# A change to a kernel

A Trainium2 kernel in raw Bass. Each change is traced through the code before it is run; then its result is given, and at the end why.

## The inputs

From the reference program:

~~~python
D_MODEL = 1024
BATCH = 1
SEQ = 512
DEPTH = 2
GRID_W = 64
CTX_LEN = 256
EPS = 1e-6
ROPE_BASE = 10000.0
QBLK = 128
GQA_HEADS = 4
GQA_KV_HEADS = 2
GQA_GROUP = GQA_HEADS // GQA_KV_HEADS
GQA_DIM = 64
NA_HEADS = 4
NA_DIM = 64
NA_WIN_ROWS = 8
NA_WIN_COLS = 16
DIFF_HEADS = 4
DIFF_QK_DIM = 32
DIFF_V_DIM = 64
MLA_HEADS = 4
MLA_NOPE = 64
MLA_ROPE = 32
MLA_V = 64
MLA_Q_LORA = 192
MLA_KV_LORA = 128
MIX_WIDTH = GQA_HEADS * GQA_DIM + NA_HEADS * NA_DIM + DIFF_HEADS * DIFF_V_DIM + MLA_HEADS * MLA_V
IN_SPLITS = (
    GQA_HEADS * GQA_DIM, GQA_KV_HEADS * GQA_DIM, GQA_KV_HEADS * GQA_DIM,
    NA_HEADS * NA_DIM, NA_HEADS * NA_DIM, NA_HEADS * NA_DIM,
    DIFF_HEADS * 2 * DIFF_QK_DIM, DIFF_HEADS * 2 * DIFF_QK_DIM, DIFF_HEADS * DIFF_V_DIM,
    MLA_Q_LORA, MLA_KV_LORA, MLA_ROPE,
)
IN_COLS = sum(IN_SPLITS)
N_EXPERTS = 16
MOE_GROUPS = 4
EXPERTS_PER_GROUP = N_EXPERTS // MOE_GROUPS
MOE_TOPK_GROUPS = 1
MOE_TOPK = 2
D_EXPERT = 256
D_SHARED = 256
~~~

The reference program's inputs, by name, type and shape:

~~~text
x: float32 [1, 512, 1024]
c: float32 [1, 1024]
ctx: float32 [1, 256, 1024]
c_ctx: float32 [1024]
w_mod: float32 [2, 1024, 6144]
b_mod: float32 [2, 6144]
norm_mix: float32 [2, 1024]
norm_ffn: float32 [2, 1024]
w_in: float32 [2, 1024, 2400]
w_out: float32 [2, 1024, 1024]
gqa_q_norm: float32 [2, 64]
gqa_k_norm: float32 [2, 64]
na_rel_bias: float32 [2, 4, 15, 31]
diff_lq1: float32 [2, 32]
diff_lk1: float32 [2, 32]
diff_lq2: float32 [2, 32]
diff_lk2: float32 [2, 32]
diff_subln: float32 [2, 64]
mla_q_norm: float32 [2, 192]
mla_w_q_up: float32 [2, 192, 384]
mla_kv_norm: float32 [2, 128]
mla_w_kv_up: float32 [2, 128, 512]
router_w: float32 [1024, 16]
router_b: float32 [16]
moe_w_gate: float32 [2, 16, 1024, 256]
moe_w_up: float32 [2, 16, 1024, 256]
moe_w_down: float32 [2, 16, 256, 1024]
shared_w_gate: float32 [2, 1024, 256]
shared_w_up: float32 [2, 1024, 256]
shared_w_down: float32 [2, 256, 1024]
final_norm: float32 [1024]
~~~

## The kernel

This version passes the check below. Parts that the changes do not touch are left out, as marked.

~~~python
import math
from contextlib import ExitStack
import numpy as np
import concourse.bass as bass
from concourse import mybir
ALU = mybir.AluOpType
ACT = mybir.ActivationFunctionType
AX = mybir.AxisListType
F32 = mybir.dt.float32
BF16 = mybir.dt.bfloat16
I32 = mybir.dt.int32
U32 = mybir.dt.uint32
P = 128
D = 1024
DEPTH = 2
SEQ = 512
CTX = 256
NTOK = SEQ + CTX
T = NTOK // P
TL = SEQ // P
TC = CTX // P
KT = D // P
GRID_W = 64
GRID_H = SEQ // GRID_W
EPS = 1e-6
IN_COLS = 2400
MCH = 512
NMCH = 6 * D // MCH
NE = 16
NG = 4
DE = 256
BIG = 1e30
TOPK = 2
NBK = [-(-((TOPK * n + NE * (P - 1)) // P) // 2) * 2 for n in (NTOK, SEQ)]
HEADS = 20
NO_ROW = 4096
PANELS = [[(2048, 352)], [(1024, 256), (1792, 256)], [(0, 512)], [(1280, 512)], [(512, 512)]]
PANEL_W = [sum(w for _, w in runs) for runs in PANELS]
PANEL_SLOT = [1, 0, 1, 0, 1]
NTU = 4 * T
NB_UNITS = [[("k", 0, 0, 512), ("k", 1, 0, 512), ("q", 0, 0, 512), ("k", 0, 512, 768), ("q", 1, 0, 512), ("k", 1, 512, 768),
             ("q", 0, 512, 768), ("q", 1, 512, 768)],
            [("k", 0, 0, 512), ("k", 1, 0, 512), ("q", 0, 0, 512), ("k", 0, 512, 768), ("q", 1, 0, 512), ("k", 1, 512, 768)]]
NB_AHEAD = 2
NB_IN_STEP = {0: [2], 1: [3], 2: [4], 3: [5], 4: [6], 5: [7]}
NB_FOR = {0: 4, 1: 6}
UNITS = [NTU + len(units) for units in NB_UNITS]
UNIT0 = [0, UNITS[0], sum(UNITS)]
LAGS = [[("kv", 8), ("lor", 7), ("mq", 9), ("g", 15), ("d", 20)], [("q", 7), ("mk", 8)]]
def rounds_of(l):
    out = []
    for u in range(NTU + 4):
        for half in range(2):
            for kind, lag in LAGS[half]:
                if 0 <= u - lag < T and not (l and u - lag >= TL and kind in ("q", "mq")):
                    out.append((u, half, kind, u - lag))
    return out
ROUNDS = [rounds_of(l) for l in range(DEPTH)]
ROUND0 = [0, len(ROUNDS[0]), len(ROUNDS[0]) + len(ROUNDS[1])]
ROUND_NO = [{(kind, j): n for n, (_, _, kind, j) in enumerate(rounds)} for rounds in ROUNDS]
ROUND_V = [sum(kind == "q" for _, _, kind, _ in rounds) for rounds in ROUNDS]
ROUND_S = [len(rounds) - v for rounds, v in zip(ROUNDS, ROUND_V)]
# ... lines 63 to 69 stand in the diff
STEPS = [("d", 0), ("g", 0), ("d", 1), ("n", 0), ("d", 2), ("m", 0), ("d", 3), ("n", 1), ("g", 1), ("m", 1)]
NS = len(STEPS)
FIRST_PRODUCT = [sum(1 if kind == "d" else 2 for kind, _ in STEPS[:k]) for k in range(NS + 1)]
# ... lines 73 to 84 stand in the diff
    parts, at = [], {}
    width = 0
    def add(name, a):
        nonlocal width
        a = np.asarray(a, np.float32).reshape(P, -1)
        at[name] = (width, width + a.shape[1])
        parts.append(a)
        width += a.shape[1]
    p = np.arange(P)
    add("ident", np.eye(P))
    add("ones", np.ones((P, P)))
    add("before", p[:, None] < p[None, :])
    for rot, heads in ((64, "64"), (32, "32")):
        half = rot // 2
        freqs = (np.float32(10000.0) ** (-np.arange(0, half, 2, dtype=np.float32) / np.float32(half))).astype(np.float32)
        cos = np.ones((NTOK, rot), np.float32)
        sin = np.zeros((NTOK, rot), np.float32)
        tok = np.arange(SEQ)
        for a, place in enumerate((tok // GRID_W, tok % GRID_W)):
            ang = place.astype(np.float32)[:, None] * freqs
            n = freqs.size
            o = a * half
            cos[:SEQ, o:o + n] = cos[:SEQ, o + n:o + 2 * n] = np.cos(ang)
            sin[:SEQ, o:o + n] = -np.sin(ang)
            sin[:SEQ, o + n:o + 2 * n] = np.sin(ang)
        add("cos" + heads, cos.reshape(T, P, rot).transpose(1, 0, 2))
        add("sin" + heads, sin.reshape(T, P, rot).transpose(1, 0, 2))
    col = p % GRID_W
    lo = np.clip(col - 8, 0, GRID_W - 16)[:, None]
    keys = np.arange(GRID_W)[None, :]
    add("window", np.where((keys >= lo) & (keys < lo + 16), 0.0, -BIG))
    add("expert", np.broadcast_to(np.arange(NE), (P, NE)))
    add("group_of", np.broadcast_to(np.arange(NE) // (NE // NG), (P, NE)))
    add("mean64", (p[:, None] // 64 == np.arange(2)[None, :]) / 64.0)
    add("block", np.broadcast_to(np.arange(NBK[0] + 1), (P, NBK[0] + 1)))
    add("place", np.broadcast_to(p, (P, P)))
    add("tile_start", np.broadcast_to(P * np.arange(T), (P, T)))
    for l, n in enumerate((NTOK, SEQ)):
        row = np.arange(TOPK)[None, None, :] * n + np.arange(n // P)[None, :, None] * P + p[:, None, None]
        add(f"pair_row{l}", row - NO_ROW)
    return np.concatenate(parts, 1), at
def span(start, size):
    return slice(start, start + size) if isinstance(start, int) else bass.ds(start, size)
class Count:
    def __init__(self, eng, sem, start):
        self.eng, self.sem, self.start, self.n = eng, sem, start, 0
    def done(self, ins):
        ins.then_inc(self.sem, 1)
        self.n += 1
        return self
    def sync(self):
        self.eng.wait_ge(self.sem, self.start + self.n)
def program(nc, A, out):
    table, at = constants()
    cst_d = nc.inline_tensor(table, name="shape_constants").ap()
    dram = lambda n, s, d=F32: nc.dram_tensor(n, s, d, kind="Internal").ap()
    x_in = [A["tokens"]] + [dram(f"x_in{l}", (NTOK, D)) for l in range(1, DEPTH)]
    x_mix = [dram(f"x_mix{l}", ((NTOK, SEQ)[l], D)) for l in range(DEPTH)]
    h2_d = [dram(f"h2_{l}", ((NTOK, SEQ)[l], D)) for l in range(DEPTH)]
    y_d = [dram(f"y{l}", (TOPK * n, D)) for l, n in enumerate((NTOK, SEQ))]
    REL_ROW = DEPTH * P
    REL_COPY = (4 * 15 + 2) * REL_ROW
    rel_d = dram("rel_padded", (1, REL_COPY))
    rel_copies = dram("rel_copies", (GRID_W, REL_COPY))
    mod_d = [dram(f"mod{l}", (2, 6 * D)) for l in range(DEPTH)]
    with ExitStack() as ctx:
        sb = lambda n, s, d=F32: ctx.enter_context(nc.sbuf_tensor(n, s, d))
        pb = lambda n, s: ctx.enter_context(nc.psum_tensor(n, s, F32))
        sem = lambda n: ctx.enter_context(nc.semaphore(n))
        cst = sb("cst", [P, table.shape[1]])
        C = lambda n: cst[:, at[n][0]:at[n][1]]
        ident, ones = C("ident"), C("ones")
        cos = {64: C("cos64").rearrange("p (t c) -> p t c", t=T), 32: C("cos32").rearrange("p (t c) -> p t c", t=T)}
        sin = {64: C("sin64").rearrange("p (t c) -> p t c", t=T), 32: C("sin32").rearrange("p (t c) -> p t c", t=T)}
        csrc = sb("csrc", [P, 2, KT])
        ctmp = sb("ctmp", [P, 2, KT])
        cs = sb("cs", [P, KT, 32])
        modcol = sb("modcol", [P, 2, 2, KT])
        gains = sb("gains", [P, 6, 64])
        lgain = sb("lgain", [P, 320])
# ... lines 165 to 184 left out
        def region(start):
            at_ = [start]
            def take(*shape, parts=P):
                n = int(np.prod(shape))
                a = arena[0:parts, at_[0]:at_[0] + n]
                at_[0] += n
                assert at_[0] <= ARENA, (shape, at_[0])
# ... lines 192 to 194 left out
            take.at = at_
# ... lines 196 to 318 left out
        score, selb, oh0, oh1, both, tmp16, tots, offs, posn = [take(T, NE) for _ in range(9)]
# ... lines 320 to 336 left out
        S0, S1, PT = pb("S0", [P, 1024]), pb("S1", [P, 1024]), pb("PT", [P, 1024])
# ... lines 338 to 346 left out
        NAMES = ["mod_w_in0", "mod_w_in1", "mod_w_in2", "mod_w_in3", "mod_w_in4", "mod_rows_in", "mod_mm", "mod_row", "mod_gain", "mod_stored",
# ... lines 348 to 351 left out
                 "xa_in", "scored", "neg_max", "exp_done", "rinv_ready", "comb_done", "p_tr", "pt_v", "pt_s", "pv_done", "o_v", "o_s",
                 "v_o", "d_stat", "d_rs", "rinv_wide", "d_fin", "op_mm", "res_mul", "x1_ready", "x1_sq",
# ... lines 354 to 395 left out
        def job_at(l, n):
            for off, job in JOBS.items():
                t, rest = divmod(n - off, NS)
                if rest == 0 and 0 <= t < tiles_of(l):
                    return t, job
# ... lines 401 to 405 left out
        def jobs_done(l, t, job):
            return NJ * (first_tile(l) + t) + JOB_NO[job] + 1
# ... lines 408 to 413 left out
        def last_use(l, t, k):
            kind, i = STEPS[k]
            job = ("c", i // 2) if kind == "d" else (kind, i)
            same = [j for j in range(NS) if (STEPS[j][0] == "d") == (kind == "d") and (kind != "d" or STEPS[j][1] % 2 == i % 2)]
            at_ = same.index(k)
            if at_:
                before, tb = STEPS[same[at_ - 1]], t
# ... lines 421 to 424 left out
            job = ("c", before[1] // 2) if before[0] == "d" else before
            return jobs_done(l, tb, job)
        def mod_in(l, n):
            loads = [k if k < 4 else k % 2 for k in range(NMCH)] + [0, 1, 2, 0] + [k % 2 for k in range(LATE, NMCH)]
            at_ = NMCH * l + n
            return loads[at_], 16 * loads[:at_ + 1].count(loads[at_])
# ... lines 431 to 441 left out
        def _(sp):
# ... lines 443 to 446 left out
            for l in range(DEPTH):
# ... lines 448 to 465 left out
                def win_load(l, p, after=None):
# ... lines 467 to 469 left out
                    at_ = 0
                    for first, width in PANELS[p]:
                        sp.dma_start(panel[p][:, :, at_:at_ + width], w_in[:, :, first:first + width]).then_inc(s["win_in"][p], 16)
                        at_ += width
                def x_load(t):
                    sp.dma_start(x_first[t], x_in[0][t * P:(t + 1) * P, :]).then_inc(s[X_IN[t]], 16)
                def gain_load(l):
                    for n, w in enumerate(("diff_lq1", "diff_lk1", "diff_lq2", "diff_lk2")):
# ... lines 478 to 548 left out
                for stream in range(2):
                    for n, w in enumerate((2, 4, 3)):
# ... lines 551 to 567 left out
                def s_weights():
                    sp.wait_ge(s["scored"], 2 * NS * gend)
# ... lines 570 to 597 left out
                def in_load(blk, b, e):
                    for n, name in enumerate(("moe_w_gate", "moe_w_up")):
# ... lines 600 to 660 left out
        def _(act):
            act.wait_ge(cond_in, 32)
            act.activation(ctmp[:, :, :], csrc[:, :, :], ACT.Exp, scale=-1.0).then_inc(s["small_exp"], 1)
            for l in range(DEPTH):
# ... lines 665 to 674 left out
                def evac_hT(t):
                    act.wait_ge(s["hT_tr"], g(t) + 1)
                    for j in range(EVAC_S):
# ... lines 678 to 715 left out
                def evac_rounds(u, half):
                    for r, (ur, hr, kind, j) in enumerate(ROUNDS[l]):
# ... lines 718 to 759 left out
                def exps(t, k):
                    nk, n = keys_of(t), NS * g(t) + k
                    for m in range(2):
                        act.wait_ge(s["neg_max"], 2 * n + m + 1)
                        if 2 * n >= 4:
                            act.wait_ge(s["p_tr"], products(t, k - 1) if k else products(t - 1, NS - 1) if t else NPROD * g(t))
# ... lines 766 to 769 left out
                def out_product(t, k):
# ... lines 771 to 774 left out
                    if kind != "d":
                        act.wait_ge(s["o_v"], V_JOBS * g(t) + sum(j != "d" for j, _ in STEPS[:k]))
                    if (kind, i) == ("d", 3) or (kind, i) == ("d", 1):
                        act.wait_ge(s["d_fin"], FINALS * g(t))
                    act.activation(t_buffer(k, 1)[:, 0:width], PT[:, 0:width], ACT.Copy).then_inc(s["pt_s"], 1)
                def out_diff(t, c):
                    act.wait_ge(s["pv_done"], jobs_done(l, t, ("c", c)))
                    act.wait_ge(s["d_fin"], FINALS * g(t) + c)
# ... lines 783 to 788 left out
                for n in range(NS * nt + 3):
                    t, k = divmod(n, NS)
# ... lines 791 to 794 left out
                    job = job_at(l, n)
                    if job and job[1][0] == "c":
                        out_diff(job[0], job[1][1])
                    if 1 <= n <= NS * nt:
                        out_product(*divmod(n - 1, NS))
# ... lines 800 to 854 left out
        def _(pe):
            pe.wait_ge(cs_ready, 3)
            for l in range(DEPTH):
# ... lines 858 to 887 left out
                def prep_rounds(u, half):
                    for r, (ur, hr, kind, j) in enumerate(ROUNDS[l]):
# ... lines 890 to 959 left out
                for u in range(NTU):
                    if u == 7:
                        pe.wait_ge(s["wsmall_in"], 16 * 10 * (l + 1))
                    unit(u)
                for n in range(NB_AHEAD):
                    nb_unit(n)
                    prep_rounds(NTU + n, 0)
                if l == 0:
                    pe.wait_ge(tables_in, 16)
                def score(t, k):
                    nk, n, (kind, i) = keys_of(t), NS * g(t) + k, STEPS[k]
                    cols = slice(t * P, t * P + P)
                    r0 = 64 * (i % 2)
                    if kind == "d":
                        maps = [(slice(r0 + 32 * m, r0 + 32 * m + 32), SL_DK + i // 2, SL_DQ + i // 2) for m in range(2)]
                    if kind == "g":
                        maps = [(slice(64 * m, 64 * m + 64), SL_AK, SL_AQ + i) for m in range(2)]
                    if kind == "n":
                        maps = [(slice(64 * m, 64 * m + 64), SL_NK + i, SL_NQ + i) for m in range(2)]
                    if kind == "m":
                        maps = [(slice(0, 96), SL_MK + 2 * i + m, SL_MQ + 2 * i + m) for m in range(2)]
                    chunks = range(0, nk, 512)
                    order = [(c0, m) for m in range(2) for c0 in chunks] if kind == "m" else [(c0, m) for c0 in chunks for m in range(2)]
                    if n:
                        pe.wait_ge(s["exp_done"], 2 * n - 1 if kind == "m" else 2 * n)
                    if t == 0 and kind == "n":
                        pe.wait_ge(s["u_evac"], UNIT0[l] + NTU + NB_FOR[i])
                    if k in (5, 9):
                        pe.wait_ge(s["o_s"], S_JOBS * g(t) + (1 if k == 5 else 2))
                        pe.matmul(S0[:, NTOK:NTOK + 2], dSq, C("mean64"), start=True, stop=True)
                    for c0, m in order:
                        rows, ks, qs = maps[m]
                        c1 = min(c0 + 512, nk)
                        if n and kind == "m" and m == 1 and c0 == 0:
                            pe.wait_ge(s["exp_done"], 2 * n)
                        mm = pe.matmul((S0, S1)[m][:, c0:c1], qk[rows, qs, cols], qk[rows, ks, NTOK - nk + c0:NTOK - nk + c1],
                                       start=True, stop=True)
                        if c1 == nk:
                            mm.then_inc(s["scored"], 1)
                def product(t, k, m):
                    nk, n, (kind, i) = keys_of(t), NS * g(t) + k, STEPS[k]
                    if kind == "d":
                        pe.wait_ge(s["comb_done"], 4 * g(t) + i + 1)
                        m = 1
                    else:
                        pe.wait_ge(s["exp_done"], 2 * n + m + 1)
                    pe.wait_ge(s["pt_v"], v_evacs(l, t, k) + (1 if m and kind != "d" else 0))
                    pe.wait_ge(s["pt_s"], s_evacs(l, t, k))
                    for c0 in range(0, nk, P):
                        tr = pe.transpose(PT[:, c0:c0 + P], p_buffer(k, m)[:, c0:c0 + P], ident)
                    if m and kind != "d":
                        pe.wait_ge(s["rinv_wide"], 6 * g(t) + sum(j != "d" for j, _ in STEPS[:k + 1]))
                        tr = pe.transpose(PT[:, nk:nk + P], rwide[k % 2].rearrange("p a b -> p (a b)"), ident)
                    if (kind, i) in CARRIERS:
                        c = CARRIERS.index((kind, i))
                        pe.wait_ge(s["d_rs"], FINALS * g(t) + c + 1)
                        c0 = nk + P * c
                        tr = pe.transpose(PT[:, c0:c0 + P], dwide[c].rearrange("p a b -> p (a b)"), ident)
                    tr.then_inc(s["p_tr"], 1)
                def values(t, job):
                    nk, (kind, i) = keys_of(t), job
                    if kind == "c":
                        bufs = PTd
                        k = STEPS.index(("d", 2 * i + 1))
                        pe.wait_ge(s["pt_s"], s_evacs(l, t, k) + 1)
                    else:
                        bufs = (PTa, PTb)
                        k = STEPS.index((kind, i))
                        pe.wait_ge(s["pt_v"], v_evacs(l, t, k) + 1)
                        pe.wait_ge(s["pt_s"], s_evacs(l, t, k) + 1)
                    done = JOB_NO[job]
                    pe.wait_ge(s["o_v"], V_JOBS * g(t) + sum(j[0] != "c" for j in list(JOBS.values())[:done]))
                    pe.wait_ge(s["o_s"], S_JOBS * g(t) + sum(j[0] == "c" for j in list(JOBS.values())[:done]))
                    v0 = {"g": V_A, "n": V_N + P * i, "c": V_D + P * i, "m": V_M + P * i}[kind]
                    for j in range(nk // P):
                        for m in range(2):
                            mm = pe.matmul(B6[64 * m:64 * m + 64, 0:P], vals[:, (NTOK - nk) // P + j, v0 + 64 * m:v0 + 64 * m + 64],
                                           bufs[m][:, j * P:j * P + P], start=j == 0, stop=j == nk // P - 1)
                    mm.then_inc(s["pv_done"], 1)
                def out_piece(t, piece):
# ... lines 1040 to 1052 stand in the diff
                pe.wait_ge(s["u_evac"], UNIT0[l] + NTU + NB_AHEAD)
                wait_all_rounds(pe, l)
# ... lines 1055 to 1062 stand in the diff
                        score(t, k)
                    for nb in nb_units_in(l, n):
                        nb_unit(nb)
                    tp, kp = divmod(n - 1, NS)
                    after = 1 <= n <= NS * nt
                    if after and STEPS[kp][0] != "d":
                        product(tp, kp, 0)
                    job = job_at(l, n)
                    if job:
                        values(*job)
                    for piece in pieces:
# ... lines 1074 to 1080 stand in the diff
                def hid_turn(m, gi, rows):
                    pe.wait_ge(s[m + "hid"], gi + 1)
                    hd = rows.rearrange("p (n k) -> p k n", k=2)
                    for j in range(2):
                        tr = pe.transpose(B7[:, j * P:(j + 1) * P], hd[:, j, :], ident)
                    tr.then_inc(s[m + "ht"], 1)
                def s_turn(t):
                    if t == nt - 1:
                        pe.wait_ge(s["h2_ready"], gend)
                    else:
                        group = int(t >= 2)
                        pe.wait_ge(s[f"hs_in{group}"], (0, (32, 16 * (T - 3))[group])[l] + (32, 16 * (nt - 3))[group])
                    if t >= 2:
                        pe.wait_ge(s["s_t_v"], g(1 if t == 2 else t))
                        pe.wait_ge(s["s_t_s"], g(1 if t == 2 else t))
                    x8 = hs_of[l][t].rearrange("p (n k) -> p k n", k=KT)
                    for j in range(KT):
                        tr = pe.transpose((S1 if t == 1 else PT)[:, j * P:(j + 1) * P], x8[:, j, :], ident)
                    tr.then_inc(s["s_tr"], 1)
                def s_gate(t):
                    pe.wait_ge(s["s_t_v"], g(t) + 1)
                    pe.wait_ge(s["s_t_s"], g(t) + 1)
                    for k in range(KT):
                        mm = pe.matmul(gbank[t][:, 0:SW], hT2[t][:, k, :], swg[:, k, :], start=k == 0, stop=k == KT - 1)
                    mm.then_inc(s["s_g"], 1)
                def s_up(t):
                    pe.wait_ge(s["v_s"], 3 * g(t) + 3)
                    for k in range(KT):
                        mm = pe.matmul(gbank[t][:, 0:DE], hT2[t][:, k, :], swu[:, k, :], start=k == 0, stop=k == KT - 1)
                    mm.then_inc(s["s_u"], 1)
                def s_turn_hid(t):
                    hid_turn("s_", g(t), s_gex[t][:, 0:DE])
                def s_down(t):
                    to = s_bank(l, t)
                    pe.wait_ge(s["s_hts"], g(t) + 1)
                    if l == 0 and 1 <= t < nt - 1:
                        pe.wait_ge(s["s_ob"], g(t))
                    if l and t >= 2:
                        pe.wait_ge(s["s_ob"], g(t) - 1)
                    pe.wait_ge(s["s_scaled"], 3 if l else 1 if t < TL else 2)
                    for c in range(2):
                        for k in range(2):
                            mm = pe.matmul(to[:, c * 512:(c + 1) * 512], hidT[t % 2][:, k, :], swd_g2[l][:, k, c * 512:(c + 1) * 512],
                                           start=k == 0, stop=k == 1)
                    mm.then_inc(s["s_d"], 1)
                def route_counts():
                    pe.wait_ge(s["r_mat"], l + 1)
                    rows = both[:, 0:nt, :].rearrange("p a b -> p (a b)")
                    pe.matmul(B6[:, 0:nt * NE], C("before"), rows, start=True, stop=True)
                    pe.matmul(B6[:, T * NE:(T + nt) * NE], ones, rows, start=True, stop=True).then_inc(s["r_cum"], 1)
                def route_table():
                    pe.wait_ge(s["r_hot"], l + 1)
                    for n in range(TOPK * nt):
                        mm = pe.matmul(B6[:, 0:NBK[l]], in_place[:, n, :], from_block[:, n, 0:NBK[l]], start=n == 0, stop=n == TOPK * nt - 1)
                    mm.then_inc(s["r_tab"], 1)
                def weight_table():
                    pe.wait_ge(s["r_weighed"], l + 1)
                    for n in range(TOPK * nt):
                        mm = pe.matmul(B6[:, 0:NBK[l]], in_place[:, n, :], in_block[:, n, 0:NBK[l]], start=n == 0, stop=n == TOPK * nt - 1)
                    mm.then_inc(s["r_tab"], 1)
                s_turn(0)
                s_turn(1)
                pe.wait_ge(s["s_w_in"], 16 * 4 * (l + 1))
                pe.wait_ge(s["res_mul"], 2 * gend)
                for t in range(nt):
                    s_gate(t)
                    if t + 2 < nt:
                        s_turn(t + 2)
                s_up(0)
                s_up(1)
                if l == 0:
                    for t in range(nt):
                        if t + 2 < nt:
                            s_up(t + 2)
                        s_turn_hid(t)
                        if t == 0:
                            pe.wait_ge(s["s_hid"], 2)
                        if t < 3:
                            n = (0, 2, 3)[t]
                            pe.wait_ge(s["mod_row"], NMCH + n)
# ... lines 1161 to 1248 left out
        def _(pool):
# ... lines 1250 to 1261 left out
            for l in range(DEPTH):
# ... lines 1263 to 1304 left out
                def diff_rstd(t, c):
                    pool.wait_ge(s["d_stat"], FINALS * g(t) + c + 1)
# ... lines 1307 to 1374 left out
        def _(dve):
# ... lines 1376 to 1387 left out
            for l in range(DEPTH):
# ... lines 1389 to 1395 left out
                def evac_hT(l, t):
# ... lines 1397 to 1400 left out
                    for j in range(EVAC_S, KT):
# ... lines 1402 to 1419 left out
                    dve.tensor_copy(modcol.rearrange("p r w k -> p w k r"), src).then_inc(s["modcol_set"], 1)
# ... lines 1421 to 1552 left out
                def maxima(t, k):
                    nk, n, (kind, h) = keys_of(t), NS * g(t) + k, STEPS[k]
                    for m in range(2):
# ... lines 1556 to 1561 left out
                        if kind == "n" and nk == NTOK:
                            if n == NS * g(0) + k:
# ... lines 1564 to 1571 left out
                def out_heads(t, job):
                    kind, i = job
                    k = STEPS.index(job)
                    dve.wait_ge(s["pv_done"], jobs_done(l, t, job))
# ... lines 1576 to 1579 left out
                    dve.tensor_tensor(OT[t % 2][:, CHUNK[job], :], B6[:, 0:P], PTb[:, nk:nk + P], ALU.mult).then_inc(s["o_v"], 1)
                def out_diff(t, c):
# ... lines 1582 to 1585 left out
                    dve.scalar_tensor_tensor(OT[t % 2][:, CHUNK["c", c], :], dO, subg[:, 0:1], over, ALU.mult, ALU.mult).then_inc(s["d_fin"], 1)
# ... lines 1587 to 1591 left out
                def normalisers(t, k):
                    nk, n, (kind, i) = keys_of(t), NS * g(t) + k, STEPS[k]
# ... lines 1594 to 1626 left out
                for n in range(NS * nt + 3):
                    t, k = divmod(n, NS)
# ... lines 1629 to 1634 left out
                    if 1 <= n <= NS * nt and STEPS[(n - 1) % NS][0] != "d":
                        out_product(*divmod(n - 1, NS))
                    job = job_at(l, n)
                    if job and job[1][0] != "c":
                        out_heads(*job)
# ... lines 1640 to 1957 left out
~~~

## The check

Each version is built for the chip and then run in the instruction-level simulator with its race detector on. The run must end, and the outputs must be finite and agree with the reference within bounds. A version can fail by a data race, a semaphore race, a deadlock, NaN or inf, wrong values, a read of memory that it has not written, or a refusal by the build. The simulator fills memory that was never written with NaN and refuses most reads of bytes that still belong to an earlier tile.

## Change 1, to the kernel above

~~~diff
--- before.py
+++ after.py
@@ -63,7 +63,7 @@
 MODS_AT = {3: 4, 5: 5, 7: 6, 9: 7, 11: 8, 13: 9, 15: 10, 17: 11}
 MODQ = MCH // 4
 LATE = 4
-EVAC_S = 4
+EVAC_S = 5
 MODS_LATE = {u + 2: n for u, n in MODS_AT.items()}
 SL_NK, SL_NQ, SL_AK, SL_AQ, SL_DK, SL_DQ, SL_MK, SL_MQ, NSL = 0, 2, 4, 5, 7, 9, 11, 15, 19
 V_A, V_N, V_D, V_M, V_W = 0, 128, 384, 640, 896
@@ -73,12 +73,14 @@
 NPROD = FIRST_PRODUCT[NS]
 JOBS = {3: ("g", 0), 4: ("c", 0), 5: ("n", 0), 7: ("m", 0), 8: ("c", 1), 9: ("n", 1), 10: ("g", 1), 11: ("m", 1)}
 CARRIERS = [("d", 3), ("m", 1)]
-PIECES = {2: (0, 3), 3: (3, 6), 4: (6, 7), 5: (7, 8), 6: (8, 11), 7: (11, 14), 8: (14, 15), 9: (15, 16)}
+PIECES = {0: (0, 1), 1: (1, 2), 2: (2, 4), 3: (4, 6), 4: (6, 7), 5: (7, 8), 6: (8, 11), 7: (11, 14), 9: (14, 16)}
+LAST_PIECES = {0: (0, 4), 1: (4, 5)}
 JOB_NO = {job: i for i, job in enumerate(JOBS.values())}
+V_JOB_NO = {job: i for i, job in enumerate(job for job in JOBS.values() if job[0] != "c")}
 NJ = len(JOBS)
 JOB_V = {"g": (0, 128), "n": (128, 256), "c": (384, 512), "m": (640, 768)}
 CHUNK = {("g", 0): 0, ("g", 1): 1, ("n", 0): 2, ("n", 1): 3, ("c", 0): 4, ("c", 1): 5, ("m", 0): 6, ("m", 1): 7}
-CHUNK_ORDER = [0, 1, 4, 6, 7, 2, 3, 5]
+CHUNK_ORDER = [0, 2, 6, 3, 4, 1, 7, 5]
 V_EVACS, S_EVACS = 6, 10
 V_JOBS, S_JOBS, FINALS = 6, 2, 2
 def constants():
@@ -1040,13 +1042,13 @@
                     c, at_ = divmod(piece, KT)
                     j = CHUNK_ORDER[at_]
                     if at_ == 0:
-                        if c == 0:
-                            pe.wait_ge(s["o_v"], V_JOBS * g(t) + V_JOBS)
                         pe.wait_ge(s["res_mul"], 2 * g(t) + c)
-                    if at_ == 2:
-                        pe.wait_ge(s["d_fin"], FINALS * g(t) + 1)
-                    if at_ == KT - 1:
-                        pe.wait_ge(s["d_fin"], FINALS * g(t) + 2)
+                    if c == 0:
+                        kind, i = [job for job in CHUNK if CHUNK[job] == j][0]
+                        if kind == "c":
+                            pe.wait_ge(s["d_fin"], FINALS * g(t) + i + 1)
+                        else:
+                            pe.wait_ge(s["o_v"], V_JOBS * g(t) + V_JOB_NO[kind, i] + 1)
                     mm = pe.matmul(B7[:, :], OT[t % 2][:, j, :], wout[:, j, c * 512:(c + 1) * 512], start=at_ == 0, stop=at_ == KT - 1)
                     if at_ == KT - 1:
                         mm.then_inc(s["op_mm"], 1)
@@ -1055,8 +1057,9 @@
                 nt = tiles_of(l)
                 for n in range(NS * nt + 3):
                     t, k = divmod(n, NS)
-                    pieces = range(*PIECES[k]) if t and t < nt and k in PIECES else []
-                    if n == NS + 2:
+                    in_step = PIECES if t < nt else LAST_PIECES
+                    pieces = range(*in_step[k]) if t and k in in_step else []
+                    if n == NS:
                         pe.wait_ge(s["u_evac"], UNIT0[l + 1])
                         pe.wait_ge(s["wout_in"], 48 * (l + 1))
                     if t < nt:
@@ -1074,7 +1077,7 @@
                         out_piece(t - 1, piece)
                     if after:
                         product(tp, kp, 1)
-                for piece in range(2 * KT):
+                for piece in range(LAST_PIECES[1][1], 2 * KT):
                     out_piece(nt - 1, piece)
                 nt = T if l == 0 else TL
                 gend = T * l + nt
~~~

### Trace

1. The hunks in order.
- `EVAC_S` 4 to 5: moves block j=4 of the `evac_hT` copies from the vector engine to the scalar engine.
- `PIECES` and new `LAST_PIECES`: the output-projection matmuls of tile t-1 (bank `B7`, `OT`, `wout`) start at step k=0 instead of k=2, and five of the last tile's move into steps NS*nt and NS*nt+1.
- New `V_JOB_NO`; new `CHUNK_ORDER`.
- `out_piece`: one wait `o_v >= 6g+6` and two `d_fin` waits are replaced by a wait per chunk when `c == 0`.
- Step loop: the `u_evac`/`wout_in` waits move from n=12 to n=10.
- Tail loop starts at piece 5.

2. `EVAC_S`. Act copies `range(EVAC_S)` = 0..4, dve copies `range(EVAC_S, KT)` = 5..7; all eight blocks are covered. Does a bank get shared? A bank holds 512 fp32 values per partition (the Trainium skill, "PSUM — Partial Sum Buffer"). The printed `s_turn` lays transposes out as `[:, j * P:(j + 1) * P]` in a `[P, 1024]` tensor: blocks 0..3 in the first bank, 4..7 in the second. With that layout for hT, a split at 4 gives each engine its own bank, and a split at 5 puts act's j=4 read in the bank dve reads for j=5..7. The same page states that a ScalarE read and a VectorE read of one bank and quadrant collide, even on disjoint columns. Act's printed wait is only `act.wait_ge(s["hT_tr"], g(t) + 1)`. The source operand of both loops and dve's waits (lines 678 on, 1397 to 1400) are left out. The question stays open on the printed lines.

3. Coverage of pieces. For 1 <= t < nt the ranges are 0-1, 1-2, 2-4, 4-6, 6-7, 7-8, 8-11, 11-14, 14-16: all 16, in order. For t = nt: n=NS*nt gives 0..3, the next step gives 4, the third has k=2, absent from `LAST_PIECES`; the tail gives 5..15. `start=at_ == 0` and `stop=at_ == KT - 1` still bracket each group. `CHUNK_ORDER` is a permutation of 0..7, and `OT` and `wout` share j, so the sum is unchanged.

4. Wait values. `V_JOB_NO`: g0=0, n0=1, m0=2, n1=3, g1=4, m1=5, the order in which `out_heads` increments `o_v` (offsets 3, 5, 7, 9, 10, 11); six entries match `V_JOBS`. For tile T with g=g(T):
- piece 0, chunk 0 (g0): `o_v >= 6g+1`
- piece 1, chunk 2 (n0): 6g+2
- piece 2, chunk 6 (m0): 6g+3
- piece 3, chunk 3 (n1): 6g+4
- piece 4, chunk 4 (c0): `d_fin >= 2g+1`
- piece 5, chunk 1 (g1): 6g+5
- piece 6, chunk 7 (m1): 6g+6
- piece 7, chunk 5 (c1): `d_fin >= 2g+2`

Each read of `OT[t % 2][:, j, :]` waits for the increment on the instruction that writes that chunk. The c=1 pieces come after these waits on the PE queue.

5. Can a wait precede its producer on the PE? For T=0, piece 0 is at n=10, piece 1 at n=11, pieces 2,3 at n=12. Their `values` jobs were issued at n=3, 5, 7, 9. Pieces come after `values(*job)` in the step. Piece 5 is at n=13 (job at 10), piece 6 at n=14 (job at 11). Piece 4 at n=13 needs `d_fin` 1, which needs carrier `("d", 3)`, k=6, whose product is issued at n=7. Piece 7 at n=15 needs carrier `("m", 1)`, product at n=10.

For the last tile of layer 0 (T=5), n=60 holds pieces 0..3, jobs at 53, 55, 57, 59. Dve's `out_heads` at its step 59 needs `pv_done` from n=59 and `p_tr` of product 58, both issued before step 60. Piece 4 at n=61 needs the first `d_fin`, whose carrier was issued at n=57. The step at which dve runs `out_diff` is left out. The tail formerly needed the same value with no PE instruction of n=62 feeding it, since n=62 has no score, product or job; n=61 issues `values(m1)` before the piece, and `after` is false there. So no PE work lies between piece 4's new and old places except pieces.

6. `res_mul` at piece 0. `pe.wait_ge(s["res_mul"], 2 * g(t) + c)` guards reuse of `B7`. For T=1, piece 0 at n=20 needs `res_mul >= 2`, the second increment of tile 0, which follows `op_mm` from piece 15. That piece now sits at n=19 (k=9, pieces 14 and 15), one step before. If dve performs that multiply at a step after something that needs PE work of n=20 issued later than the piece, the two block each other. After the piece in n=20 comes `product(1, 9, 1)`. The old order had piece 0 at n=22. Dve's placement of `res_mul` is in lines left out (1640 on, or 1629 to 1634). For T=5 the case is n=60 needing tile 4's second increment after n=59. Piece 8 stays at k=6 after piece 7 at k=5, as before, a one-step gap. The new gap 19 to 20 has the same size, which fits a multiply placed one step after `op_mm`, yet the place within dve's step is unseen: dve's `out_product` at step 20 handles k=9, kind "m", and waits on products; map 0 is issued before the pieces. A multiply placed after `out_product` and `out_heads` of step 20 needs `product(tp, kp, 0)` and `values(g1)`, both ahead of piece 0 on the PE. No cycle follows from printed lines.

7. The moved `u_evac` wait. At n=10, `u_evac >= UNIT0[l + 1]` needs every neighbourhood unit evacuated. Layer 0 has 8 units; 0,1 run ahead and `NB_IN_STEP` issues 2..7 at steps 0..5. Layer 1 has 6. All are issued before n=10, so the wait can be met, and it still precedes piece 0, the first `B7` write of the projection. `wout_in >= 48 * (l + 1)` likewise precedes the first read of `wout`; the SP waits ahead of that load are left out.

8. Overwrite of `OT`. Tile T+2 first writes `OT[T % 2]` at n=10T+23; the last read by tile T is piece 15 at n=10T+19, unchanged. `B7` reuse afterwards: `pe.wait_ge(s["res_mul"], 2 * gend)` is untouched.

9. Weighing. The rescheduled pieces close on printed lines: coverage, per-chunk waits and producers issued earlier all hold, with a residual deadlock risk at the n=20 `res_mul` wait. The split at 5 is met first, in the first tile's hT evacuation of layer 0. 4 blocks of 128 fp32 equal exactly one bank, the printed turn uses that layout, and the only printed act wait is on the transposes, so both engines are released by the PE and nothing printed orders act's j=4 read against dve's reads of 5..7. The uncertainty is whether the source is laid out so and whether read-against-read is flagged by the race detector. The forecast is a PSUM bank conflict at `evac_hT`, with a pass the main alternative.

Verdict before the run: it fails with a data race (chance of passing: 45 in 100).

### Result

The version failed with a data race.

~~~text
PsumBankConflict: PSUM bank conflict (core 0): DVE READ(PT) and the earlier Activation READ(PT) both use PSUM bank 5, partitions 0-31, and nothing orders them: the earlier instruction is Activation instruction #8 and engine DVE is only synchronized with Activation instructions through #3.
Prior Instruction I-699 : ACT Activation out=[dt.float32@arena_set+15360:[[49928, 128], [1, 128]]] in=[dt.float32@PT_set+512:[[1024, 128], [1, 128]], dt.float32@modcol_set+4:[[32, 128], [1, 1]], dt.float32@modcol_set+12:[[32, 128], [1, 1]], 0] func=ActivationFunctionType.Identity  update:S[hT_evac]++1
Current Instruction I-9771 : DVE TensorScalarPtr wait:S[modcol_set]>=1 out=[dt.float32@arena_set+16128:[[49928, 128], [1, 128]]] in=[dt.float32@PT_set+640:[[1024, 128], [1, 128]], dt.float32@modcol_set+13:[[32, 128], [1, 1]], dt.float32@modcol_set+5:[[32, 128], [1, 1]]] op0=AluOpType.mult reverse0=False op1=AluOpType.add reverse1=False apply_transpose=False is_tensor_scalar_addr=False is_scalar_tensor_tensor=False is_tensor_tensor_scan=False negate_second_output=False 
~~~

## Trying a fix

Step 2 of the trace found it. The Activation reads `PT` at +512, block j=4, for `EVAC_S = 5`; DVE reads `PT` at +640, block 5. 512 fp32 values fill a bank, so both use bank 5, and DVE's printed wait, on `modcol_set`, does not cover Activation instruction #8. A split at 4 separates the banks.

~~~diff
--- before.py
+++ after.py
@@ -64,5 +64,5 @@
 MODQ = MCH // 4
 LATE = 4
-EVAC_S = 5
+EVAC_S = 4
 MODS_LATE = {u + 2: n for u, n in MODS_AT.items()}
 SL_NK, SL_NQ, SL_AK, SL_AQ, SL_DK, SL_DQ, SL_MK, SL_MQ, NSL = 0, 2, 4, 5, 7, 9, 11, 15, 19
~~~

With the split at 4 the Activation reads blocks 0 to 3 and DVE blocks 4 to 7, one bank each, as in the version that passed. The rescheduled pieces stay. The first fault stopped the run before any of them ran, so a second fault may show: the `res_mul` wait at step 20, where the place of DVE's multiply is left out, or the first `d_fin` wait at step 61. The per-chunk waits agree on the printed lines. Chance of passing: 77 in 100.

The patched version passed the check.

The run confirms that with the split back at 4 the rescheduled pieces, their per-chunk waits and the moved `u_evac` wait pass together; the patched version was not run on a chip. The patch cures the fault, since the two engines read different banks of `PT`. It gives up the hunk that moved block 4 to the scalar engine. No hunk was tested alone.

## Why change 1 failed

The rule comes from the Trainium skill, "PSUM — Partial Sum Buffer": two engines on one bank and quadrant at once collide, read against read and disjoint columns included. Before the change the split at column 512, a bank boundary, protected these reads without a wait between the engines. By that page a chip would be harmed whenever the two reads overlap in time: `PSUM_COLLISION`, status 1004, and mostly wrong data for the readers (not run on a chip).

The trace in hindsight. Step 2 decided it and holds; step 9 ranked it first. Step 2 rested on left-out lines, borrowing the layout from `s_turn`. The message settles both doubts of step 9: its offsets confirm the layout, and read against read is flagged. Steps 5, 6 and 7 rested on unseen DVE placement and SP waits. The patched version keeps the rescheduled pieces and ran to its end in the simulator, so the `res_mul` deadlock feared in step 6 did not occur there.

To carry over. When a change moves the split of a PSUM evacuation between the scalar and vector engines, multiply the split index by the block width and check that it falls on a multiple of 512 fp32 values, counted from a bank boundary. If it does not, and both engines read the same 32-partition quadrant, look for a semaphore that orders their reads of the shared bank.
